# Two hybrid layers: spatial gating, forget-gate and memory attention, feed-forward blocks

A Trainium2 kernel in Tile, and a series of changes to it. Each change is traced through the code, then its result is given.

The kernel keeps the residual stream in `h` and runs `layer_a`, a feed-forward block, `layer_b` and a second feed-forward block over 512 tokens. Operands are cut into `hi` and `lo` F32R parts, and `mm3` accumulates three products of them in PSUM. In `layer_b`, `attend` walks sixteen heads as a software pipeline: at each pass it computes the logits of one head, finishes the head before it, and runs filler work from `before` and `between` at the steps named "F". `out_part` multiplies the first finished `mixed` inputs by the output weights during that walk, and the tail made by `mix_tail` adds the rest. Semaphores come from the framework, which tracks reads and writes in the order in which the code traces them; tiles of one tag share a fixed number of slots.

## The inputs

The reference program's inputs, by name, type and shape:

~~~text
x: float32 [1, 512, 1024]
mem: float32 [1, 256, 1024]
ln_mix_pre: float32 [2, 1024]
ln_mix_post: float32 [2, 1024]
ln_ffn_pre: float32 [2, 1024]
ln_ffn_post: float32 [2, 1024]
ln_mem: float32 [2, 1024]
w_mem_kv: float32 [2, 1024, 512]
w_out: float32 [2, 1024, 1024]
w_ffn_gate: float32 [2, 1024, 2816]
w_ffn_up: float32 [2, 1024, 2816]
w_ffn_down: float32 [2, 2816, 1024]
w_in_a: float32 [1, 1024, 1792]
w_spatial: float32 [1, 6, 128, 128]
b_spatial: float32 [1, 6, 128]
ln_v_g: float32 [1, 768]
ln_v_b: float32 [1, 768]
ln_shared: float32 [1024]
w_shared_kv: float32 [1024, 1548]
b_forget: float32 [12]
w_in_b: float32 [1, 1024, 1024]
~~~

## The kernel

This version passes the check below. Parts that the changes do not touch are left out, as marked.

~~~python
from contextlib import ExitStack, contextmanager
import concourse.bass as bass
import concourse.tile as tile
from concourse import mybir
from concourse._compat import with_exitstack
F32 = mybir.dt.float32
F32R = mybir.dt.float32r
BF16 = mybir.dt.bfloat16
AF = mybir.ActivationFunctionType
ALU = mybir.AluOpType
AX = mybir.AxisListType
PSUM = bass.MemoryType.PSUM
P = 128
T = 512
D = 1024
KT = 8
TB = T // P
NMEM = 256
MAIN = 768
NG = 6
HID = 22
HEADS = 12
MH = 4
RMS_EPS = 1e-6
LN_EPS = 1e-5
NEG = -1.0e30
G_MIX_PRE, G_MIX_POST, G_FFN_PRE, G_FFN_POST, G_MEM, G_SHARED = 0, 2, 4, 6, 8, 10
HALVES = ((0, 256), (256, 512))
FULL = (0, 512)
ORDER = (6, 7, 0, 1, 2, 3, 4, 5)
@with_exitstack
def hybrid(ctx: ExitStack, tc: tile.TileContext, i: dict, out: bass.AP):
    nc = tc.nc
    cp = ctx.enter_context(tc.tile_pool(name="const", bufs=1))
    ap = ctx.enter_context(tc.tile_pool(name="acts", bufs=36))
    yp = ctx.enter_context(tc.tile_pool(name="plain", bufs=12))
    tp = ctx.enter_context(tc.tile_pool(name="temps", bufs=4))
    wp = ctx.enter_context(tc.tile_pool(name="weights", bufs=4))
    sp = ctx.enter_context(tc.tile_pool(name="small", bufs=8))
    dp = ctx.enter_context(tc.tile_pool(name="rows", bufs=1, space=bass.MemoryType.DRAM))
    pp = ctx.enter_context(tc.tile_pool(name="psum", bufs=3, space=PSUM))
    n_of = {}
    last_load, last_exp, last_parts = [None], [None], [None, None]
    def name(s):
        n_of[s] = n_of.get(s, 0) + 1
        return f"{s}_{n_of[s]}"
    def act(s, dt=F32R, shape=(P, T)):
        return ap.tile(list(shape), dt, tag="a", name=name(s))
    def plain(s, shape=(P, T), dt=F32):
        return yp.tile(list(shape), dt, tag="y", name=name(s))
    def prob(s, shape=(P, T)):
        return tp.tile(list(shape), F32, tag="p", name=name(s), bufs=6)
    def temp(s, shape=(P, T), tag="t", bufs=4, dt=F32):
        return tp.tile(list(shape), dt, tag=tag, name=name(s), bufs=bufs)
    def small(s, n=4, dt=F32):
        return sp.tile([P, n], dt, tag=f"s{n}", name=name(s))
    def ps(tag, shape=(P, T), s="ps"):
        return pp.tile(list(shape), F32, tag=tag, name=name(s), bufs=2 if tag == "tr" else 3)
    V, A, PE, G = nc.vector, nc.scalar, nc.tensor, nc.gpsimd
# ... lines 60 to 74 left out
    gains = cp.tile([P, 11 * 8 + 8], F32, name="gains")
    nc.scalar.dma_start(gains, i["gains"])
    def gain(block, k):
        c = block * KT + k
        return gains[:, c : c + 1]
    ident = cp.tile([P, P], F32, name="ident")
# ... lines 81 to 84 left out
    tri = cp.tile([P, T], F32R, name="tri")
# ... lines 86 to 91 left out
    neg = cp.tile([P, T], BF16, name="neg")
    V.tensor_copy(neg, neg_f)
    avg = cp.tile([P, 1], F32, name="avg")
    V.memset(avg, 1.0 / D)
    mhalf = cp.tile([P, 4], F32, name="mhalf")
    V.memset(mhalf, -0.5)
    rms_eps = cp.tile([P, 1], F32, name="rms_eps")
    V.memset(rms_eps, RMS_EPS)
    early = cp.tile([P, 1], F32, name="early")
    A.activation(early, avg, AF.Copy, scale=2.0)
    def pair_of_parts(n=512, aside=False):
        if aside:
            return act("whi"), act("wlo")
        return (wp.tile([P, max(n, 512)], F32R, tag="hi", name=name("whi"), bufs=8)[:, :n],
                wp.tile([P, max(n, 512)], F32R, tag="lo", name=name("wlo"), bufs=8)[:, :n])
    def cut(pair, w):
        return [(pair[0][:, d : d + w], pair[1][:, d : d + w]) for d in range(0, pair[0].shape[1], w)]
    def loaded(src):
        raw = wp.tile([P, 1024], F32, tag="raw", name=name("raw"), bufs=4)
        last_load[0] = nc.sync.dma_start(raw, src)
        return raw
    def loaded_four(src):
        raw = wp.tile([P, 1024], F32, tag="raw", name=name("raw"), bufs=4)
        last_load[0] = nc.sync.dma_start(raw.rearrange("p (m c) -> p m c", m=4), src)
        return raw.rearrange("p (m k c) -> p m k c", m=4, k=2)
    def prepared(src, shape, aside=False):
        raw = wp.tile([P, 1024], F32, tag="raw", name=name("raw"), bufs=4)
# ... lines 119 to 121 left out
        return weight_parts(raw, shape, aside)
    def weight_parts(raw, shape, aside=False):
        n = shape[0] * shape[1]
        parts = []
# ... lines 126 to 129 left out
        return parts
    def moving_pair(src, aside=False):
        four = loaded_four(src)
        parts = []
# ... lines 134 to 137 left out
        return parts
    def out_weights(layer, kp, dh, aside=False):
        return moving_pair(i["w_out"][layer, 4 * dh : 4 * dh + 4, :, 256 * kp : 256 * kp + 256]
                           .rearrange("m p c -> p m c"), aside)
    def down_weights(layer, k, dh, aside=False):
        return moving_pair(i["w_down"][layer, 4 * dh : 4 * dh + 4, :, k : k + 2, :]
                           .rearrange("m p k c -> p m (k c)"), aside)
    def token_products(o, x, w, tb, start, stop):
        c = slice(tb * P, (tb + 1) * P)
        return mm3(o.rearrange("p (m c) -> p m c", c=P), (x[0][:, c], x[1][:, c]), w, start, stop)
    def mm3(o, w, x, start, stop, more=False):
        PE.matmul(o, w[0], x[0], start=start, stop=False, skip_group_check=more)
        PE.matmul(o, w[0], x[1], start=False, stop=False, skip_group_check=more)
        return PE.matmul(o, w[1], x[0], start=False, stop=stop, skip_group_check=more)
    def group(ws, xs, cols, tags, nk=KT, what="ps", after={}, lag=0):
        c0, c1 = cols
        outs = [ps(t, (P, c1 - c0), s=what) for t in tags]
        def step(b, k):
            mm3(outs[b], ws[b][k], (xs[k][0][:, c0:c1], xs[k][1][:, c0:c1]), k == 0, k == nk - 1)
# ... lines 157 to 165 left out
    def queue(blocks):
        fs, loads = [], {}
        for load, some in blocks:
            loads.setdefault(max(len(fs) - 3, 0), []).append(load)
            fs += some
        def run(n):
            for f in (*loads.get(n, ()), fs[n]):
                f()
        return [lambda n=n: run(n) for n in range(len(fs))]
    def take(pieces, n):
        some = pieces[:n]
        del pieces[:n]
        return some
    def later(src_dst):
        with tc.issue_after(last_load[0].ins):
            for dst, src in src_dst:
                nc.sync.dma_start(dst, src)
    def split(src, hi, lo, eng=None):
        last_parts[:] = A.copy(hi, src), (eng or V).tensor_sub(lo, src, hi)
    def split_aside(src, hi, lo, aside):
        if not aside:
            return split(src, hi, lo)
        A.copy(hi, src)
        A.activation(lo, hi, AF.Copy, scale=-1.0)
        G.dma_start(lo, src, accum_op=ALU.add)
    def scaled_parts(src, g, hi, lo):
        last_parts[:] = (A.activation(hi, src, AF.Copy, scale=g),
                         V.scalar_tensor_tensor(out=lo, in0=src, scalar=g, in1=hi, op0=ALU.mult, op1=ALU.subtract))
# ... lines 194 to 202 left out
    def rsqrt(dst, src, n):
        G.tensor_tensor(out=dst, in0=src, in1=mhalf[:, :n], op=ALU.pow)
    class Norm:
        def __init__(self, width=T):
            self.r4 = small("r4")
            self.acc, self.width = None, width
# ... lines 209 to 229 left out
        def sums(self, tb, cols):
            return [self.acc[:, c + tb * P : c + (tb + 1) * P] for c in range(0, T, self.width)]
        def spread(self, cols, dst=None):
            c0, c1 = cols
            rb = ps("tr", (P, c1 - c0), s="rb")
            broadcast(self.r4, range(c0 // P, c1 // P), rb, c0)
            if dst is None:
                return rb
            V.tensor_copy(dst[:, c0:c1], rb)
    class PairNorm(Norm):
        def __init__(self):
            self.r4 = small("r4")
            self.sq = {}
# ... lines 243 to 251 left out
        def sums(self, tb, cols):
            return [self.sq[0, cols][:, 0, tb * P - cols[0] : (tb + 1) * P - cols[0]]]
    h = cp.tile([P, KT, T], F32, name="h")
    rbc = cp.tile([P, T], F32, name="rbc")
    def normed_parts(block, k, cols, hi, lo):
        c0, c1 = cols
        scaled_parts(h[:, k, c0:c1], gain(block, k), hi[:, c0:c1], lo[:, c0:c1])
    def parts(s):
        return [(act(f"{s}hi"), act(f"{s}lo")) for _ in range(KT)]
    mem_kv = []
    rmem = cp.tile([P, NMEM], F32, name="rmem")
    r4m = cp.tile([P, 2], F32, name="r4m")
    def load_mem():
        tiles = [plain("mem", (P, 2, NMEM)) for _ in range(KT // 2)]
        for k2, t in enumerate(tiles):
            nc.sync.dma_start(t, i["mem"][:, 2 * k2 : 2 * k2 + 2, :])
        return tiles
# ... lines 269 to 273 left out
    def rows(j):
        return slice(64 * j, 64 * j + 64), slice(64 - 64 * j, 128 - 64 * j)
# ... lines 276 to 281 left out
    def mem_key_weights(layer):
        return [prepared(i["w_mem_k"][layer, m], (KT, P)) for m in range(2)]
    def mem_inputs(layer, memt):
        xs = []
        for k in range(KT):
            t = act("mparts", shape=(P, 2, NMEM))
            scaled_parts(memt[k // 2][:, k % 2, :], gain(G_MEM + layer, k), t[:, 0, :], t[:, 1, :])
            xs.append((t[:, 0, :], t[:, 1, :]))
        return xs
    def mem_project(layer, xs, wk):
# ... lines 292 to 319 left out
        return keys, vals
    def store(src, mixed, m):
        mixed[m] = act("mixedhi"), act("mixedlo")
        split(src, *mixed[m])
    class PairInputs:
        def __init__(self, aside):
            self.us, self.aside = [], aside
        def combine(self):
# ... lines 328 to 344 left out
    joined = {}
    def join(o, mixed, m, j):
        own, _ = rows(j)
        paired = isinstance(mixed[m], PairInputs)
# ... lines 349 to 362 left out
        def __init__(self):
            self.nmx, self.sm = small("nmx"), small("sm")
            self.p, self.tr = {}, {}
# ... lines 366 to 394 left out
        def __init__(self, layer, pr, j, q, dst):
            super().__init__()
            self.kv, self.pr, self.j, self.q, self.dst = mem_kv[layer], pr, j, q[pr], dst
            self.blocks = (0, 1)
# ... lines 399 to 407 left out
        def transpose(self, b):
            self.turn(b, [self.p[tb][:, b * P : (b + 1) * P] for tb in range(TB)])
# ... lines 410 to 417 left out
    class FoxHead(Softmax):
        TURNS = ((0,), (1, 3), (2,))
        by_scalar = (3,)
        def __init__(self, pr, j, vals, dst):
            super().__init__()
            self.pr, self.j, self.vals, self.dst = pr, j, vals, dst
            self.blocks = (0, 1, 2)
# ... lines 425 to 437 left out
        def transpose(self, b):
            self.turn(b, [self.p[tb][:, sb * P : (sb + 1) * P] for sb in self.TURNS[b] for tb in range(sb, TB)])
        def values(self, b):
# ... lines 441 to 450 left out
            if b == 2:
                return join(self.o, self.dst, self.pr, self.j)
    def attend(heads, before={}, between={}):
        steps = ("T0", "S3", "F0", "T1", "S2", "N3", "F1", "V0", "S1", "N2", "T2", "F2", "S0", "N1", "V1", "N0",
                 "F3", "V2", "F4")
        r, late = None, []
        for n, u in enumerate(list(heads) + [None]):
            more = list(between.get(n, ()))
            due = [len(more) * (x + 1) // 5 for x in range(5)]
            ahead = list(before.get(n, ()))
            done = 0
            for what in steps:
                x = int(what[1])
                if what[0] == "F":
                    for f in late + ahead[:1] + more[done : due[x]]:
                        f()
                    late, ahead = [], ahead[1:]
                    done = due[x]
                elif what[0] in "SN":
                    if u:
                        (u.logits if what[0] == "S" else u.norm)(x)
                elif r and x in r.blocks:
                    rest = (r.transpose if what[0] == "T" else r.values)(x)
                    if rest:
                        late.append(rest)
            assert not ahead
            r = u
        for f in late:
            f()
    def mem_heads(layer, q, mixed):
        heads = [MemHead(layer, pr, j, q, mixed) for pr in range(2) for j in range(2)]
        return heads
    gained, gain_row = {}, [None]
    def row_of_gains(block):
        gain_row[0] = dp.tile([KT, P], F32, name="row")
# ... lines 486 to 489 left out
    def spread_gains():
        row = gain_row[0]
        gain_row[0] = wp.tile([P, D], F32, tag="raw", name=name("raw"), bufs=4)
        nc.sync.dma_start(gain_row[0], row.rearrange("a b -> (a b)").partition_broadcast(P))
    def layer_a():
# ... lines 495 to 497 left out
        wq, raws = ([], []), [wp.tile([P, 1024], F32, tag="raw", name=name("raw"), bufs=4) for _ in range(2)]
        def query_weights(m, c0, c1):
            last_load[0] = nc.sync.dma_start(raws[m][:, c0:c1], i["w_a_q"][m][:, c0:c1])
            for c in range(c0, c1, 512):
                pair = pair_of_parts()
                split(raws[m][:, c : c + 512], *pair)
                wq[m].extend(cut(pair, P))
        def tokens(k0, k1):
            nc.sync.dma_start(h[:, k0:k1, :], i["x"][:, k0:k1, :])
            for k in range(k0, k1):
# ... lines 508 to 518 left out
        def value_block(j):
            w, o = [], []
            def load():
                for kh in range(2):
                    w.extend(prepared(i["w_a_v"][j, kh], (4, 256)))
            def piece(tk, kh):
                if kh == 0:
                    o.append(ps("lg" if (j, tk) == (0, 2) else "mm", (P, 256), s="v"))
                c = slice(tk * P, (tk + 1) * P)
                for k in range(4 * kh, 4 * kh + 4):
                    mm3(o[tk], (a[k][0][:, c], a[k][1][:, c]), w[k], k == 0, k == KT - 1)
                if kh:
                    evacs.append(lambda: evacuate(tk))
                if pre.done:
                    while evacs:
                        evacs.pop(0)()
# ... lines 535 to 539 left out
        with tc.tile_pool(name="sgu", bufs=1) as lp:
            bsp = lp.tile([P, NG, P], F32, name="bsp")
            us, wu = [], []
            def gate_block(m):
                o = []
                def load():
                    wu.append(prepared(i["w_a_u"][m], (KT, P)))
                def piece(n):
                    if n == 0:
                        o.append(ps("mm", s="u"))
                    for k in range(2 * n, 2 * n + 2):
                        mm3(o[0], wu[m][k], a[k], k == 0, k == KT - 1)
                    if n == 3:
                        us.append(plain("u"))
                        V.tensor_mul(us[m], o[0], rbc)
# ... lines 555 to 600 left out
            vrows = lp.tile([2 * NG, P], F32, name="vrows")
            vcols = lp.tile([P, 2 * NG], F32, name="vcols")
# ... lines 603 to 605 left out
            wsf = wp.tile([P, 1024], F32, tag="raw", name="wsf", bufs=4)
# ... lines 607 to 611 left out
            mv = lp.tile([P, TB, 2], F32, name="mv")
            rv = small("rv")
            def gate_inputs(m):
                while len(wu) < min(m + 2, NG):
                    wu.append(prepared(i["w_a_u"][len(wu)], (KT, P)))
                [o] = group([wu[m]], a, FULL, ["mm"])
                us.append(plain("u"))
                V.tensor_mul(us[m], o, rbc)
                A.activation(us[m], us[m], AF.Gelu_apprx_tanh)
            def stats():
                for tk in range(TB):
                    st = sp.tile([P, 3, 6], F32, tag="bn", name=name("bn"))
                    for j in range(3):
                        V.bn_stats(out=st[:, j, :], in_=vg[j, tk // 2][:, tk % 2, :])
                    V.bn_aggr(out=mv[:, tk, :], in_=st)
                V.tensor_scalar_add(rv, mv[:, :, 1], LN_EPS)
                rsqrt(rv, rv, 4)
            def normed(j):
                for tp2 in range(2):
                    vt = vg[j, tp2]
                    for n in range(2):
                        tk = 2 * tp2 + n
                        V.tensor_scalar(out=vt[:, n, :], in0=vt[:, n, :], scalar1=mv[:, tk, 0:1],
                                        scalar2=rv[:, tk : tk + 1], op0=ALU.subtract, op1=ALU.mult)
                    hi, lo = act("vhi", shape=(P, 2, 256)), act("vlo", shape=(P, 2, 256))
                    split(vt, hi, lo)
                    vp[j, tp2] = (hi, lo)
            def spatial(g):
                t = temp("s", (P, TB, P))
                for tp2 in range(2):
                    o = ps(("mm", "lg")[tp2], (P, 2, 2, P), s="s")
                    hi, lo = vp[g // 2, tp2]
                    c = slice((g % 2) * P, (g % 2 + 1) * P)
                    for n in range(2):
                        PE.matmul(o[:, n, :, :], hi[:, n, c], ws[g], start=True, stop=True)
                        PE.matmul(o[:, n, 0, :], lo[:, n, c], ws[g][:, 0, :], start=False, stop=True, skip_group_check=True)
                    two = t[:, 2 * tp2 : 2 * tp2 + 2, :]
                    A.activation(two, o[:, :, 1, :], AF.Copy, scale=vcols[:, g : g + 1])
                    V.scalar_tensor_tensor(out=two, in0=o[:, :, 0, :], scalar=vcols[:, g : g + 1], in1=two,
                                           op0=ALU.mult, op1=ALU.add)
                V.tensor_add(t, t, bsp[:, g, :].unsqueeze(1).to_broadcast([P, TB, P]))
                t2 = temp("sgu")
                V.tensor_mul(t2, t.rearrange("p a b -> p (a b)"), us[g])
                if g > 1:
                    return store(t2, mixed, g)
                pairs[1].us.append(t2)
                pairs[g].combine()
            stats()
            ws = []
            for n in range(3):
                both = wp.tile([P, 536], F32R, tag=("hi", "lo")[n % 2], name=name("ws"), bufs=8)[:, :512].rearrange(
# ... lines 663 to 685 left out
            us_out = []
            for m in range(3, NG):
                spatial(m - 3)
                gate_inputs(m)
                if m > 3:
                    us_out.append(OutSeven(0, m - 4, pairs[m - 4], m > 4))
            steps = list(out_sevens(us_out))
            for g in range(3, NG):
                spatial(g)
                for f in take(steps, 2 if g < NG - 1 else 3):
                    f()
            [ys] = steps
        return mix_tail(0, mixed, ys)
    def tail_of(xs, load, ys, eps=None, last=False):
        ws = {}
        nk = len(xs)
        def urgent(tb):
            return tc.high_priority() if tb == TB - 1 and not last else ExitStack()
        ss, v, r = small("ss", 12), small("v"), small("r")
        def tail(tb, halfway=None):
            if not ws:
                for dh in range(2):
                    for kp in range(nk // 2):
                        ws[kp, dh] = load(kp, dh, dh == 1)
            c = slice(tb, tb + 1)
            added = last and tb >= TB - 2
            final = last and tb == TB - 1
            if added:
                gained[tb] = [plain("yg") for _ in range(2)]
            two = small("two", 1) if final else None
            at = [(0, 0, 4), (1, 0, 2), (1, 2, 4)] if final else [(0, 0, 4), (1, 0, 4)]
            for n, (dh, m0, m1) in enumerate(at):
                cols, own = slice(m0 * P, m1 * P), slice(0, (m1 - m0) * P)
                o = ps("lg" if dh > m0 else "mm", s="y")
                for k in range(nk):
                    w = [part[:, m0:m1, :] for part in ws[k // 2, dh][k % 2]]
                    end = token_products(o[:, own], xs[k], w, tb, k == 0, k == nk - 1)
                y = ys[tb][dh][:, cols]
                with urgent(tb):
                    added_last = V.tensor_add(y, o[:, own], y)
                    if added and not (final and n == 2):
                        V.tensor_mul(gained[tb][dh][:, cols], y, gain_row[0][:, 512 * dh + m0 * P : 512 * dh + m1 * P])
                    junk = temp("sq", (P, T), "sq", 3, BF16)
                    one = ss[:, 3 * tb + n : 3 * tb + n + 1]
                    A.activation(junk[:, cols], y, AF.Square, scale=1.0 / 32, accum_out=one)
                    if final and n == 2:
                        log = small("log", 1)
                        A.activation(log, one, AF.Ln, bias=run)
                        A.activation(r[:, c], log, AF.Exp, scale=-0.5)
                    elif n == len(at) - 1:
                        total = V.scalar_tensor_tensor(out=v[:, c], in0=one, scalar=run, in1=eps[:, c] if eps is not None else rms_eps,
                                               op0=ALU.add, op1=ALU.add)
                    elif n:
                        V.scalar_tensor_tensor(out=two, in0=one, scalar=run, in1=eps[:, c], op0=ALU.add, op1=ALU.add)
                        run = two
                    else:
                        run = one
                if halfway and n == 0:
                    halfway()
            if final:
                cols = slice(2 * P, 4 * P)
                V.scalar_tensor_tensor(out=gained[tb][1][:, cols], in0=ys[tb][1][:, cols], scalar=r[:, c],
                                       in1=gain_row[0][:, 6 * P :], op0=ALU.mult, op1=ALU.mult)
                for k0, k1 in ((0, 1), (1, 4), (4, 6)):
                    y = gained[tb][k0 // 4][:, k0 % 4 * P : ((k1 - 1) % 4 + 1) * P]
                    A.activation(y, y, AF.Copy, scale=r[:, c])
                return end, added_last
            with urgent(tb):
                rsqrt(r[:, c], v[:, c], 1)
                for y in gained[tb] if added else ys[tb]:
                    A.activation(y, y, AF.Copy, scale=r[:, c])
            return end, added_last
        return tail, ys
    def turned(ys, k, tbs, out):
        for n, tb in enumerate(tbs):
            row_turned(ys[tb], k, out[:, n * P : (n + 1) * P])
    def row_turned(y, k, out):
        PE.transpose(out, y[k // 4][:, k % 4 * P : (k % 4 + 1) * P], ident)
    def residual(o, k, cols, post):
        c0, c1 = cols
        V.scalar_tensor_tensor(out=h[:, k, c0:c1], in0=o, scalar=gain(post, k), in1=h[:, k, c0:c1],
                               op0=ALU.mult, op1=ALU.add)
    def out_part(layer, mixed):
        ys = [[None] * 2 for _ in range(TB)]
        def block(dh):
            w, o = [], []
            def load():
                for kp in range(2):
                    w.extend(out_weights(layer, kp, dh))
            def piece(tb, n):
                if n == 0:
                    o.append(ps("mm", s="y"))
                for k in range(2 * n, 2 * n + 2):
                    token_products(o[tb], mixed[ORDER[k]], w[k], tb, k == 0, k == 3)
                if n == 1:
                    ys[tb][dh] = plain("y")
                    A.copy(ys[tb][dh], o[tb])
            return load, [lambda tb=tb, n=n: piece(tb, n) for tb in range(TB) for n in range(2)]
        return ys, [block(dh) for dh in range(2)]
    class OutSeven:
        def __init__(self, layer, kp, inputs, spare):
            self.inputs = inputs
            src = lambda dh, x: (i["w_out"][layer, 4 * dh : 4 * dh + 4, :, 256 * kp + P * x : 256 * kp + P * x + P]
                                 .rearrange("m p c -> p m c"))
            if spare:
                some = [plain("wo").rearrange("p (m c) -> p m c", m=4) for _ in range(4)]
                for n, a in enumerate(some):
                    last_load[0] = nc.sync.dma_start(a, src(n // 2, n % 2))
            else:
                raws = [loaded_four(i["w_out"][layer, 4 * dh : 4 * dh + 4, :, 256 * kp : 256 * kp + 256]
                                    .rearrange("m p c -> p m c")) for dh in range(2)]
                some = [r[:, :, x, :] for r in raws for x in range(2)]
            self.a11, self.a12, self.r1, self.a22 = some
            self.r3 = prob("r3").rearrange("p (m c) -> p m c", m=4)
            last_load[0] = nc.sync.dma_start(self.r3, src(0, 0))
            G.dma_start(self.r3, src(1, 0), accum_op=ALU.add)
            G.dma_start(self.r1, src(1, 1), accum_op=ALU.add)
# ... lines 803 to 814 left out
    def out_sevens(us):
        ys = [[None] * 2 for _ in range(TB)]
        def to(tb, dh):
            ys[tb][dh] = plain("y")
            return ys[tb][dh]
        chain, other = [ps("tr", s="oc") for _ in range(2)], [ps("mm", s="ol") for _ in range(2)]
        some = [prob("p7") for _ in range(2)]
        def both(outs, n, done, start=False):
            ws = [u.weights(n) for u in us]
            for x, o in enumerate(outs):
                for u, w in zip(us, ws):
                    u.product(o, x, n, w, start and u is us[0], u is us[-1])
                with tc.high_priority():
                    done(x)
        def leave(x):
            A.copy(to(x, 0), other[x])
        yield lambda: both(other, 7, lambda x: A.activation(some[x], other[x], AF.Copy, scale=-1.0), True)
        yield lambda: both(chain, 1, lambda x: A.copy(other[x], chain[x]), True)
        yield lambda: both(other, 2, leave)
        yield lambda: both(chain, 6, lambda x: A.copy(other[x], chain[x]))
        yield lambda: both(other, 4, lambda x: V.tensor_sub(to(x, 1), some[x], other[x]))
        yield lambda: both(chain, 5, lambda x: V.tensor_sub(to(x + 2, 1), some[x], chain[x]))
        yield lambda: both(chain, 3, lambda x: A.copy(to(x + 2, 0), chain[x]))
        yield ys
    def mix_tail(layer, mixed, ys):
        return tail_of([mixed[k] for k in ORDER[4:]], lambda kp, dh, aside: out_weights(layer, 2 + kp, dh, aside), ys)
    def boundary(phase, post, pre, nnorm, dst, block, evac, scaled=None):
        tail, ys = phase
        h0, h1 = HALVES
        xs = {} if scaled is not None else [None] * KT
        def turn(half, pairs):
            cols = HALVES[half]
            c0, c1 = cols
            for j in pairs:
                tr = ps("tr", s="yt")
                for x in range(2):
                    turned(ys, 2 * j + x, (2 * half, 2 * half + 1), tr[:, 256 * x : 256 * x + 256])
                for x in range(2):
                    if scaled is None and half == 0:
                        xs[2 * j + x] = act("xshi"), act("xslo")
                    residual(tr[:, 256 * x : 256 * x + 256], 2 * j + x, cols, post)
                    if scaled is None:
                        normed_parts(pre, 2 * j + x, cols, *xs[2 * j + x])
                if scaled is not None:
                    scaled[j, half] = plain("hs", (P, 2, 256))
                    for x in range(2):
                        A.activation(scaled[j, half][:, x, :], h[:, 2 * j + x, c0:c1], AF.Copy,
                                     scale=gain(pre, 2 * j + x))
                    xs[j, half] = pair_parts("xs", scaled[j, half])
                nnorm.pair(j, cols)
        def inputs(half):
            if scaled is not None:
                return [tuple(t[:, k % 2, :] for t in xs[k // 2, half]) for k in range(KT)]
            c0, c1 = HALVES[half]
            return [tuple(t[:, c0:c1] for t in xs[k]) for k in range(KT)]
        tail(0)
        phase_parts = tuple(last_parts)
        tail(1)
        with behind(phase_parts):
            ws = [block(n, n >= 2) for n in range(4)]
        tail(2)
        turn(0, range(2))
        tail(3, lambda: turn(0, (2,)))
        turn(0, (3,))
        outs = group(ws, inputs(0), h0, ["mm", "lg"] * 2, lag=3,
                     after={3: lambda: turn(1, range(2)), 5: lambda: turn(1, range(2, 4)),
                            6: lambda: nnorm.finish(h0, "mm")})
        def give(done):
            nnorm.spread(h0, dst)
            evac(done, h0)
        outs = group(ws[:2], inputs(1), h0, ["mm", "lg"], after={1: lambda done=outs: give(done)})
        nnorm.finish(h1)
        outs += group(ws[2:], inputs(1), h0, ["mm", "lg"])
        def close():
            nnorm.spread(h1, dst)
            evac(outs, h1)
        return xs, close
    def pair_parts(s, src, room=None):
        hi, lo = room or [act(f"{s}{n}", shape=(P, 2, 256)) for n in ("hi", "lo")]
        split(src, hi, lo)
        return hi, lo
    def combined(xs, scaled, xp):
        t3, d2, t4 = [], [], []
        for j in range(2):
            b11, b12, b21, b22 = (scaled[x] for x in ((j, 0), (j, 1), (j + 2, 0), (j + 2, 1)))
            V.tensor_sub(b11, b11, b12)
            V.tensor_sub(b12, b22, b12)
            t3.append(pair_parts("t3", b12))
            V.scalar_tensor_tensor(out=b22, in0=b11, scalar=-1.0, in1=b22, op0=ALU.mult, op1=ALU.subtract)
            d2.append(pair_parts("d2", b22))
            V.scalar_tensor_tensor(out=b21, in0=b22, scalar=-1.0, in1=b21, op0=ALU.mult, op1=ALU.subtract)
            t4.append([xp.tile([P, 2, 256], F32R, tag="t4", name=name("t4")) for _ in range(2)])
            split_aside(b21, *t4[j], True)
        def end():
            for j in range(2):
                split_aside(scaled[j, 0], *xs[j, 1], True)
        halves = lambda pairs: [tuple(t[:, x, :] for t in p) for p in pairs for x in range(2)]
        quadrant = lambda j, half: halves([xs[j, half], xs[j + 1, half]])
        return (quadrant(0, 0), halves(t3), quadrant(2, 0), halves(d2), halves(t4), quadrant(2, 1), quadrant(0, 1)), end
    class Seven:
        def __init__(self, xs, src, tag, rows):
            self.xs, self.rows = xs, rows
            w1, w2 = loaded(src(0)), loaded(src(1))
            self.a = [w[:, d : d + 512] for w in (w1, w2) for d in (0, 512)]
            self.x, self.p = ps(tag, s="x"), ps(tag, (P, 256), s="a")
            self.q = ps(tag, (P, 256), s="e")
            self.s1, self.s2 = prob("s1"), prob("s2")
        def parts(self, src):
            pair = pair_of_parts()
            split(src, *pair)
            return pair
        def sums(self):
# ... lines 927 to 933 left out
            V.tensor_add(a12, a11, a12)
        def product(self, o, w, n, more=False):
            for k, w in enumerate(cut(w, P)):
                mm3(o, w, self.xs[n][k], k == 0 and not more, k == KT // 2 - 1, more)
        def run(self, what):
# ... lines 939 to 956 left out
            else:
                self.product(self.q, self.parts(self.s3), 1)
                A.copy(s2[:, right], self.q)
        def end(self):
            left, right = (slice(*c) for c in HALVES)
            s1, s2 = self.s1, self.s2
# ... lines 963 to 995 left out
    def feed_forward(layer, phase, xp, meanwhile=None):
# ... lines 997 to 1023 left out
        class Inner:
            def __init__(self, aside):
                self.aside, self.u = aside, {}
            def __call__(self, row, u):
# ... lines 1028 to 1030 left out
            def combine(self, u0, u1):
                left, right = (slice(*c) for c in HALVES)
                first = tp.tile([P, 2, 256], F32R, tag="acc", name=name("b11"), bufs=2)
# ... lines 1034 to 1045 left out
        class DownSeven:
            def __init__(self, k, spare):
                if spare:
                    self.a = [plain("wd").rearrange("p (m c) -> p m c", m=4) for _ in range(4)]
                    for n, a in enumerate(self.a):
                        last_load[0] = nc.sync.dma_start(
                            a, i["w_down"][layer, 4 * (n // 2) : 4 * (n // 2) + 4, :, k + n % 2, :].rearrange("m p c -> p m c"))
                else:
                    raws = []
                    for dh in range(2):
                        raw = wp.tile([P, 1024], F32, tag="raw", name=name("raw"), bufs=4)
                        last_load[0] = nc.sync.dma_start(
                            raw.rearrange("p (m c) -> p m c", m=4),
                            i["w_down"][layer, 4 * dh : 4 * dh + 4, :, k : k + 2, :].rearrange("m p k c -> p m (k c)"))
                        raws.append(raw.rearrange("p (m k c) -> p m k c", m=4, k=2))
                    self.a = [r[:, :, x, :] for r in raws for x in range(2)]
            def sums(self, pair):
# ... lines 1063 to 1070 left out
                self.w.update({5: a21, 6: a11, 7: s3})
            def parts(self, src, aside=False):
                pair = pair_of_parts()
                split_aside(src, *(t.rearrange("p (m c) -> p m c", m=4) for t in pair), aside)
                return pair
            def weights(self, n):
# ... lines 1077 to 1083 left out
                return w
            def product(self, outs, n, start, stop):
                w = self.weights(n)
                for x, o in enumerate(outs):
# ... lines 1088 to 1091 left out
        def down_sevens(us, pairs):
            def put(x, to):
# ... lines 1094 to 1096 left out
                return some
            def both(outs, n):
                ws = [u.weights(n) for u in us]
                for x, o in enumerate(outs):
                    for u, w in zip(us, ws):
                        end = u.one(o, x, n, w, False, u is b)
                return end
# ... lines 1104 to 1136 left out
        fs = [(act("fhi"), act("flo")) for _ in range(2)]
        def first(n, aside):
            return prepared(i["w_up" if n % 2 else "w_gate"][layer, n // 2], (KT, P), aside)
        def evac_first(outs, cols):
            for m in range(2):
                hidden(outs[2 * m], outs[2 * m + 1], fs[m], cols)
# ... lines 1143 to 1184 left out
    def layer_b(phase, fp):
# ... lines 1186 to 1196 left out
        first = (6, 7, 0, 1)
        def evac_first(outs, cols):
            for m, o in zip(first, outs):
                queries(m, o, cols)
# ... lines 1201 to 1210 left out
        split_vals = [fp.tile([P, TB, 2, 2, 64], F32R, name=f"vals{n}") for n in range(2)]
# ... lines 1212 to 1215 left out
        def key_block(m):
            w, o = [], []
            def load():
                w.extend(prepared(i["w_k"][m], (KT, P)))
            def piece(n):
                if n == 0:
                    o.append(ps("mm", s="k"))
                for k in range(2 * n, 2 * n + 2):
                    mm3(o[0], w[k], s_act[k], k == 0, k == KT - 1)
                if n == 3:
                    keys.append(act("k", F32))
                    V.tensor_mul(keys[m], o[0], rbc)
            return load, [lambda n=n: piece(n) for n in range(4)]
        def fsmall(s, dt=F32):
            return sp.tile([P, TB, HEADS], dt, tag="fs", name=name(s), bufs=10)
        wf = wp.tile([P, KT, HEADS], F32, tag="wf", name="wf", bufs=1)
        bf = cp.tile([P, HEADS], F32, name="bf")
        later([(wf, i["w_f"]), (bf, i["b_f"].partition_broadcast(P))])
        z, sums = fsmall("z"), {}
        def value_block(j):
            w, o = [], []
            width = 256 + (0 if j else HEADS)
            def load():
                for kh in range(2):
                    if j:
                        w.extend(prepared(i["w_v"][j, kh], (4, 256)))
                        continue
                    raw = loaded(i["w_v"][j, kh]).rearrange("p (a b) -> p a b", b=256)
                    for x in range(0, 4, 2):
                        pair = [t.rearrange("p (a b) -> p a b", a=2) for t in pair_of_parts(2 * width)]
                        k = 4 * kh + x
                        split(raw[:, x : x + 2, :], *(t[:, :, :256] for t in pair))
                        split(wf[:, k : k + 2, :], *(t[:, :, 256:] for t in pair))
                        w.extend(tuple(t[:, y, :] for t in pair) for y in range(2))
            def piece(tk, kh):
                if kh == 0:
                    o.append(ps("mm", (P, width), s="v"))
                c = slice(tk * P, (tk + 1) * P)
                for k in range(4 * kh, 4 * kh + 4):
                    mm3(o[tk], (s_act[k][0][:, c], s_act[k][1][:, c]), w[k], k == 0, k == KT - 1)
                if kh:
                    if tk % 2 == 0:
                        vals[j, tk // 2] = plain("vf", (P, 2, 256))
                    A.activation(vals[j, tk // 2][:, tk % 2, :], o[tk][:, :256], AF.Copy, scale=r4b[:, tk : tk + 1])
                    if j == 0:
                        V.scalar_tensor_tensor(out=z[:, tk, :], in0=o[tk][:, 256:], scalar=r4b[:, tk : tk + 1], in1=bf,
                                               op0=ALU.mult, op1=ALU.add)
# ... lines 1263 to 1279 left out
        def cumulate():
# ... lines 1281 to 1287 left out
            cc = sums["cc"] = tp.tile([P, T], F32R, tag="acc", name="cc", bufs=2)
# ... lines 1289 to 1297 left out
        def pair_split(pr):
            pair["q"], pair["k"] = pair_of_parts(), pair_of_parts()
            split(qs[pr], *pair["q"])
            split(keys[pr], *pair["k"])
        def head_parts(u, n):
            own, other = rows(u.j)
            qc, kc = qcs[n % 2], kcs[n % 2]
            u.parts = qa, qc, ka, kc = act("qa"), qc, act("ka"), kc
            (qh, ql), (kh, kl) = pair["q"], pair["k"]
            for dst, src in ((qa[own, :], qh), (qa[other, :], ql), (ka[own, :], kh), (ka[other, :], kh),
                             (qc[:64, :], qh), (kc[:64, :], kl)):
                nc.sync.dma_start(dst.bitcast(F32), src[own, :].bitcast(F32))
            cc = sums["cc"]
            nc.sync.dma_start(qc[66:68, :].bitcast(F32), cc[n : n + 33 : 32, :].bitcast(F32))
            nc.sync.dma_start(kc[64:66, :].bitcast(F32), cc[64 + n : 64 + n + 33 : 32, :].bitcast(F32))
        heads, before = mem_heads(1, qm, mixed), {}
        for n in range(HEADS):
            pr, j = divmod(n, 2)
            u = FoxHead(pr, j, split_vals[pr % 2], mixed)
            def values(u=u):
                for t2 in range(2):
                    src = vals[u.pr // 2, t2][:, :, (u.pr % 2) * P : (u.pr % 2 + 1) * P]
                    dst = u.vals[:, 2 * t2 : 2 * t2 + 2]
                    split(src.rearrange("p a (b c) -> p a b c", b=2), dst[:, :, :, 0, :], dst[:, :, :, 1, :])
            make = lambda u=u, n=n: head_parts(u, n)
            before[len(heads) - 1] = [make] if j else [lambda pr=pr: pair_split(pr), make, values]
            heads.append(u)
        ys, outs = out_part(1, mixed)
        more = queue(outs)
        between = {n: take(fill, c) for n, c in enumerate((5, 5, 5, 5, 4, 4, 4, 4, 3, 3, 3, 3))}
        between[1].insert(4, forget)
        between[2].insert(3, cumulate)
        for n, c in zip(range(12, 17), (2, 3, 3, 4, 4)):
            between[n] = take(more, c)
        assert not fill and not more
        attend(heads, before, between)
        return mix_tail(1, mixed, ys)
    phase = layer_a()
    def memory():
        xs = mem_inputs(1, load_mem())
        yield
        mem_kv.append(mem_project(1, xs, mem_key_weights(1)))
        yield
    with tc.tile_pool(name="ffn0", bufs=4) as xp:
        phase = feed_forward(0, phase, xp, memory())
    with tc.tile_pool(name="fox", bufs=1) as fp:
        phase = layer_b(phase, fp)
    with tc.tile_pool(name="ffn1", bufs=4) as xp:
        tail, ys = feed_forward(1, phase, xp)
    def give_added(tb, order, tags, queues=(nc.sync,), end=None, held={}):
        c = (tb * P, (tb + 1) * P)
        for n, some in enumerate(order):
            tr = ps(tags[n], (P, len(some), P), s="yt")
            k0, k1 = some[0], some[-1] + 1
            with behind([end] if end else ()):
                for x, k in enumerate(some):
                    row_turned(gained[tb], k, tr[:, x, :])
            with behind(held.get(n, ())):
# ... lines 1356 to 1383 left out
def kernel(**inputs):
# ... lines 1385 to 1420 left out
    aps = {n[3:]: nc.dram_tensor(n, a.shape, mybir.dt.from_np(a.dtype), kind="ExternalInput").ap()
           for n, a in arrays.items()}
    out = nc.dram_tensor("out", (P, KT, T), F32, kind="ExternalOutput").ap()
# ... lines 1424 to 1429 left out
~~~

## The check

Each version is built for the chip and then run in the instruction-level simulator with its race detector on. The run must end, and the outputs must be finite and agree with the reference within bounds. A version can fail by a data race (a PSUM bank conflict among them), a semaphore race, a deadlock, NaN or inf, wrong values, a read of memory that it has not written, or a refusal by the build. The simulator fills memory that was never written with NaN and refuses most reads of bytes that still belong to an earlier tile. Tile gives a tile its slot at its first write; tiles of one tag take their slots in the order in which the code first writes them, while other ready work may be reordered; a deadlock over slots is found when the kernel is built.

## Change 1, to the kernel above

~~~diff
--- before.py
+++ after.py
@@ -634,7 +634,7 @@
                         V.tensor_scalar(out=vt[:, n, :], in0=vt[:, n, :], scalar1=mv[:, tk, 0:1],
                                         scalar2=rv[:, tk : tk + 1], op0=ALU.subtract, op1=ALU.mult)
                     hi, lo = act("vhi", shape=(P, 2, 256)), act("vlo", shape=(P, 2, 256))
-                    split(vt, hi, lo)
+                    split_aside(vt, hi, lo, j > 0)
                     vp[j, tp2] = (hi, lo)
             def spatial(g):
                 t = temp("s", (P, TB, P))
@@ -695,7 +695,7 @@
                 for f in take(steps, 2 if g < NG - 1 else 3):
                     f()
             [ys] = steps
-        return mix_tail(0, mixed, ys)
+        return mix_tail(0, mixed, ys, 4)
     def tail_of(xs, load, ys, eps=None, last=False):
         ws = {}
         nk = len(xs)
@@ -765,22 +765,22 @@
         c0, c1 = cols
         V.scalar_tensor_tensor(out=h[:, k, c0:c1], in0=o, scalar=gain(post, k), in1=h[:, k, c0:c1],
                                op0=ALU.mult, op1=ALU.add)
-    def out_part(layer, mixed):
+    def out_part(layer, mixed, nk):
         ys = [[None] * 2 for _ in range(TB)]
         def block(dh):
             w, o = [], []
             def load():
-                for kp in range(2):
+                for kp in range(nk // 2):
                     w.extend(out_weights(layer, kp, dh))
             def piece(tb, n):
                 if n == 0:
                     o.append(ps("mm", s="y"))
                 for k in range(2 * n, 2 * n + 2):
-                    token_products(o[tb], mixed[ORDER[k]], w[k], tb, k == 0, k == 3)
-                if n == 1:
+                    token_products(o[tb], mixed[ORDER[k]], w[k], tb, k == 0, k == nk - 1)
+                if n == nk // 2 - 1:
                     ys[tb][dh] = plain("y")
                     A.copy(ys[tb][dh], o[tb])
-            return load, [lambda tb=tb, n=n: piece(tb, n) for tb in range(TB) for n in range(2)]
+            return load, [lambda tb=tb, n=n: piece(tb, n) for tb in range(TB) for n in range(nk // 2)]
         return ys, [block(dh) for dh in range(2)]
     class OutSeven:
         def __init__(self, layer, kp, inputs, spare):
@@ -836,8 +836,9 @@
         yield lambda: both(chain, 5, lambda x: V.tensor_sub(to(x + 2, 1), some[x], chain[x]))
         yield lambda: both(chain, 3, lambda x: A.copy(to(x + 2, 0), chain[x]))
         yield ys
-    def mix_tail(layer, mixed, ys):
-        return tail_of([mixed[k] for k in ORDER[4:]], lambda kp, dh, aside: out_weights(layer, 2 + kp, dh, aside), ys)
+    def mix_tail(layer, mixed, ys, nk):
+        return tail_of([mixed[k] for k in ORDER[nk:]],
+                       lambda kp, dh, aside: out_weights(layer, nk // 2 + kp, dh, aside), ys)
     def boundary(phase, post, pre, nnorm, dst, block, evac, scaled=None):
         tail, ys = phase
         h0, h1 = HALVES
@@ -889,9 +890,9 @@
             nnorm.spread(h1, dst)
             evac(outs, h1)
         return xs, close
-    def pair_parts(s, src, room=None):
-        hi, lo = room or [act(f"{s}{n}", shape=(P, 2, 256)) for n in ("hi", "lo")]
-        split(src, hi, lo)
+    def pair_parts(s, src, aside=False):
+        hi, lo = [act(f"{s}{n}", shape=(P, 2, 256)) for n in ("hi", "lo")]
+        split_aside(src, hi, lo, aside)
         return hi, lo
     def combined(xs, scaled, xp):
         t3, d2, t4 = [], [], []
@@ -899,9 +900,9 @@
             b11, b12, b21, b22 = (scaled[x] for x in ((j, 0), (j, 1), (j + 2, 0), (j + 2, 1)))
             V.tensor_sub(b11, b11, b12)
             V.tensor_sub(b12, b22, b12)
-            t3.append(pair_parts("t3", b12))
+            t3.append(pair_parts("t3", b12, aside=True))
             V.scalar_tensor_tensor(out=b22, in0=b11, scalar=-1.0, in1=b22, op0=ALU.mult, op1=ALU.subtract)
-            d2.append(pair_parts("d2", b22))
+            d2.append(pair_parts("d2", b22, aside=True))
             V.scalar_tensor_tensor(out=b21, in0=b22, scalar=-1.0, in1=b21, op0=ALU.mult, op1=ALU.subtract)
             t4.append([xp.tile([P, 2, 256], F32R, tag="t4", name=name("t4")) for _ in range(2)])
             split_aside(b21, *t4[j], True)
@@ -1322,16 +1323,16 @@
             make = lambda u=u, n=n: head_parts(u, n)
             before[len(heads) - 1] = [make] if j else [lambda pr=pr: pair_split(pr), make, values]
             heads.append(u)
-        ys, outs = out_part(1, mixed)
+        ys, outs = out_part(1, mixed, 6)
         more = queue(outs)
         between = {n: take(fill, c) for n, c in enumerate((5, 5, 5, 5, 4, 4, 4, 4, 3, 3, 3, 3))}
         between[1].insert(4, forget)
         between[2].insert(3, cumulate)
-        for n, c in zip(range(12, 17), (2, 3, 3, 4, 4)):
+        for n, c in zip(range(12, 17), (4, 5, 5, 5, 5)):
             between[n] = take(more, c)
         assert not fill and not more
         attend(heads, before, between)
-        return mix_tail(1, mixed, ys)
+        return mix_tail(1, mixed, ys, 6)
     phase = layer_a()
     def memory():
         xs = mem_inputs(1, load_mem())
~~~

The change runs six of the eight layer-1 output products inside `attend` instead of four, leaving two for `mix_tail`, and makes the `lo` parts of `vt` for `j > 0` and of `t3` and `d2` through `split_aside`. Two things are to be checked: whether each `mixed[ORDER[k]]` is stored before the piece in `between` that reads it, and whether each `lo` is complete before the matmuls that read it.

`heads` holds four memory heads and then twelve `FoxHead` entries, so the two heads of pr 3 have indices 10 and 11. In pass 12 of `attend`, `r` is head 11, with j = 1. Its `values(2)` calls `join` at step "V2", which stands after "F3", and what `join` returns runs in "F4". By `own, _ = rows(j)` this head owns partitions 64 to 127 of `joined[3]`.

`between[12]` has four pieces, so `due` is [0, 1, 2, 3, 4]. Each token block now has three pieces, and "F3" runs the third, `piece(0, 2)`. It reads k = 4 and k = 5, which are `mixed[2]` and `mixed[3]`. `mixed[2]` was joined in pass 10. `mixed[3]` has no earlier write, so no wait covers it, and the matmuls read bytes that still belong to an earlier tile of `acts`.

In `split_aside`, `A.activation` and then `G.dma_start` write `lo`, both traced before the matmuls, which wait for them; that place holds. The early read of `mixed[3]` is refused, and a chip would multiply stale data.

Verdict: it reads memory that it has not written, or goes out of bounds.

Result: the version read memory that it had not written, or went out of bounds.

~~~text
RuntimeError: Attempt to read data for sbuf tensor mixedhi_16_8850 (id: 1509) accessed memory that's potentially conflicting with
  - slo_2_7265 (line 48, id: 1229)
~~~

## Change 2, to the kernel above

~~~diff
--- before.py
+++ after.py
@@ -634,7 +634,7 @@
                         V.tensor_scalar(out=vt[:, n, :], in0=vt[:, n, :], scalar1=mv[:, tk, 0:1],
                                         scalar2=rv[:, tk : tk + 1], op0=ALU.subtract, op1=ALU.mult)
                     hi, lo = act("vhi", shape=(P, 2, 256)), act("vlo", shape=(P, 2, 256))
-                    split(vt, hi, lo)
+                    split_aside(vt, hi, lo, j > 0)
                     vp[j, tp2] = (hi, lo)
             def spatial(g):
                 t = temp("s", (P, TB, P))
@@ -695,7 +695,7 @@
                 for f in take(steps, 2 if g < NG - 1 else 3):
                     f()
             [ys] = steps
-        return mix_tail(0, mixed, ys)
+        return mix_tail(0, mixed, ys, 4)
     def tail_of(xs, load, ys, eps=None, last=False):
         ws = {}
         nk = len(xs)
@@ -765,22 +765,22 @@
         c0, c1 = cols
         V.scalar_tensor_tensor(out=h[:, k, c0:c1], in0=o, scalar=gain(post, k), in1=h[:, k, c0:c1],
                                op0=ALU.mult, op1=ALU.add)
-    def out_part(layer, mixed):
+    def out_part(layer, mixed, nk):
         ys = [[None] * 2 for _ in range(TB)]
         def block(dh):
             w, o = [], []
             def load():
-                for kp in range(2):
+                for kp in range(nk // 2):
                     w.extend(out_weights(layer, kp, dh))
             def piece(tb, n):
                 if n == 0:
                     o.append(ps("mm", s="y"))
                 for k in range(2 * n, 2 * n + 2):
-                    token_products(o[tb], mixed[ORDER[k]], w[k], tb, k == 0, k == 3)
-                if n == 1:
+                    token_products(o[tb], mixed[ORDER[k]], w[k], tb, k == 0, k == nk - 1)
+                if n == nk // 2 - 1:
                     ys[tb][dh] = plain("y")
                     A.copy(ys[tb][dh], o[tb])
-            return load, [lambda tb=tb, n=n: piece(tb, n) for tb in range(TB) for n in range(2)]
+            return load, [lambda tb=tb, n=n: piece(tb, n) for tb in range(TB) for n in range(nk // 2)]
         return ys, [block(dh) for dh in range(2)]
     class OutSeven:
         def __init__(self, layer, kp, inputs, spare):
@@ -836,8 +836,9 @@
         yield lambda: both(chain, 5, lambda x: V.tensor_sub(to(x + 2, 1), some[x], chain[x]))
         yield lambda: both(chain, 3, lambda x: A.copy(to(x + 2, 0), chain[x]))
         yield ys
-    def mix_tail(layer, mixed, ys):
-        return tail_of([mixed[k] for k in ORDER[4:]], lambda kp, dh, aside: out_weights(layer, 2 + kp, dh, aside), ys)
+    def mix_tail(layer, mixed, ys, nk):
+        return tail_of([mixed[k] for k in ORDER[nk:]],
+                       lambda kp, dh, aside: out_weights(layer, nk // 2 + kp, dh, aside), ys)
     def boundary(phase, post, pre, nnorm, dst, block, evac, scaled=None):
         tail, ys = phase
         h0, h1 = HALVES
@@ -889,9 +890,9 @@
             nnorm.spread(h1, dst)
             evac(outs, h1)
         return xs, close
-    def pair_parts(s, src, room=None):
-        hi, lo = room or [act(f"{s}{n}", shape=(P, 2, 256)) for n in ("hi", "lo")]
-        split(src, hi, lo)
+    def pair_parts(s, src, aside=False):
+        hi, lo = [act(f"{s}{n}", shape=(P, 2, 256)) for n in ("hi", "lo")]
+        split_aside(src, hi, lo, aside)
         return hi, lo
     def combined(xs, scaled, xp):
         t3, d2, t4 = [], [], []
@@ -899,9 +900,9 @@
             b11, b12, b21, b22 = (scaled[x] for x in ((j, 0), (j, 1), (j + 2, 0), (j + 2, 1)))
             V.tensor_sub(b11, b11, b12)
             V.tensor_sub(b12, b22, b12)
-            t3.append(pair_parts("t3", b12))
+            t3.append(pair_parts("t3", b12, aside=True))
             V.scalar_tensor_tensor(out=b22, in0=b11, scalar=-1.0, in1=b22, op0=ALU.mult, op1=ALU.subtract)
-            d2.append(pair_parts("d2", b22))
+            d2.append(pair_parts("d2", b22, aside=True))
             V.scalar_tensor_tensor(out=b21, in0=b22, scalar=-1.0, in1=b21, op0=ALU.mult, op1=ALU.subtract)
             t4.append([xp.tile([P, 2, 256], F32R, tag="t4", name=name("t4")) for _ in range(2)])
             split_aside(b21, *t4[j], True)
@@ -1322,16 +1323,16 @@
             make = lambda u=u, n=n: head_parts(u, n)
             before[len(heads) - 1] = [make] if j else [lambda pr=pr: pair_split(pr), make, values]
             heads.append(u)
-        ys, outs = out_part(1, mixed)
+        ys, outs = out_part(1, mixed, 6)
         more = queue(outs)
-        between = {n: take(fill, c) for n, c in enumerate((5, 5, 5, 5, 4, 4, 4, 4, 3, 3, 3, 3))}
+        between = {n: take(fill, c) for n, c in enumerate((4,) * 11 + (3, 1))}
         between[1].insert(4, forget)
         between[2].insert(3, cumulate)
-        for n, c in zip(range(12, 17), (2, 3, 3, 4, 4)):
-            between[n] = take(more, c)
+        for n, c in zip(range(12, 17), (2, 5, 5, 6, 6)):
+            between[n] = between.get(n, []) + take(more, c)
         assert not fill and not more
         attend(heads, before, between)
-        return mix_tail(1, mixed, ys)
+        return mix_tail(1, mixed, ys, 6)
     phase = layer_a()
     def memory():
         xs = mem_inputs(1, load_mem())
~~~

The change runs six layer-1 output products inside `attend`, respaces `fill` and `more` over `between`, and makes some `lo` parts through `split_aside`. Two things are to be checked: whether `mixed[2]` and `mixed[3]` are stored before the first piece with `n == 2` runs, and whether the `hi` and `lo` slots of tag bufs 8 can be freed in order for both blocks' six weight pairs.

Head 11 is the j = 1 `FoxHead` of pr 3 and is `r` in pass 12 of `attend`. Its "V2" step calls `join`, and "F4" runs `late` before any piece. `between[12]` holds one `fill` entry and two of `more`, so `due` is [0, 1, 1, 2, 3]: "F3" runs `piece(0, 0)` and "F4" runs `piece(0, 1)`, which stop at k = 3. The first piece with `n == 2` is the third of `more`, in "F0" of pass 13. `mixed[2]` was joined in pass 10 and `mixed[3]` in pass 12, so both precede it.

Each `load` makes six pairs, and `queue` puts the second block's load before entry 12 - 3 = 9, in pass 14. The first block then holds six of eight slots. The other two, from the last `pair_split`, have their last readers in `head_parts` of head 15, at "F0" of that pass, so two new pairs take them. The next four wait for `w[0]` to `w[3]` of the first block, last read by entries 9 and 10. Those matmuls need no second-block weight, so no circle forms.

The slower `fill` has 48 entries, as many as three value blocks of eight pieces and six key blocks of four. Queued in order of need, these must reach 12, 16, 28, 32, 44 and 48 before passes 3, 5, 7, 9, 11 and 13, where the six `pair_split` calls run; the new counts reach 12, 20, 28, 36, 44 and 48.

Verdict: it passes the check.

Result: the version passed the check.

## Change 3, on top of change 2

~~~diff
--- before.py
+++ after.py
@@ -776,11 +776,11 @@
                 if n == 0:
                     o.append(ps("mm", s="y"))
                 for k in range(2 * n, 2 * n + 2):
-                    token_products(o[tb], mixed[ORDER[k]], w[k], tb, k == 0, k == nk - 1)
-                if n == nk // 2 - 1:
+                    token_products(o[tb], mixed[ORDER[k]], w[k], tb, k == 0, k == 3)
+                if n == 1:
                     ys[tb][dh] = plain("y")
                     A.copy(ys[tb][dh], o[tb])
-            return load, [lambda tb=tb, n=n: piece(tb, n) for tb in range(TB) for n in range(nk // 2)]
+            return load, [lambda tb=tb, n=n: piece(tb, n) for tb in range(TB) for n in range(2)]
         return ys, [block(dh) for dh in range(2)]
     class OutSeven:
         def __init__(self, layer, kp, inputs, spare):
~~~

The change makes `piece` in `out_part` stop after four products and lists two pieces per token block, while `load` and `mix_tail` keep `nk` of six. Two things are to be checked: whether every `k` of `ORDER` is multiplied into `ys` exactly once across `out_part` and `mix_tail`, and whether the counts given to `take` leave `more` empty at the assert.

`ORDER` is (6, 7, 0, 1, 2, 3, 4, 5). `piece` runs k from `2 * n` to `2 * n + 1`, and n is now only 0 or 1, so `out_part` multiplies k = 0 to 3: `mixed[6]`, `mixed[7]`, `mixed[0]` and `mixed[1]`. At `n == 1` the sum is copied to `ys[tb][dh]`. `mix_tail(1, mixed, ys, 6)` passes `ORDER[6:]`, which gives `mixed[4]` and `mixed[5]` with the weights of kp = 3. `load` still makes `w[4]` and `w[5]`, but no matmul reads them. The products of `mixed[2]` and `mixed[3]`, two of eight, enter no `ys[tb][dh]`.

`more` now has 2 blocks of 4 token blocks with 2 pieces, 16 entries. The counts 2, 5, 5, 6, 6 add up to 24, but `take` slices and so stops at the end: it returns 2, 5, 5, 4 and 0 pieces. `more` is empty, and `assert not fill and not more` passes.

The kernel therefore builds and runs to its end, and every token's layer-1 mixing output lacks a quarter of its 1024-wide contraction. The normalization in the tail cannot restore those terms.

Verdict: it gives wrong values.

Result: the version gave wrong values.

~~~text
output 0 (1, 512, 1024): relative error 3.170e-01 (under 2e-2 is asked for); farthest at (0, 339, 404): -1.1296013593673706 for -4.658396244049072
~~~

## Change 4, on top of change 2

~~~diff
--- before.py
+++ after.py
@@ -634,7 +634,7 @@
                         V.tensor_scalar(out=vt[:, n, :], in0=vt[:, n, :], scalar1=mv[:, tk, 0:1],
                                         scalar2=rv[:, tk : tk + 1], op0=ALU.subtract, op1=ALU.mult)
                     hi, lo = act("vhi", shape=(P, 2, 256)), act("vlo", shape=(P, 2, 256))
-                    split_aside(vt, hi, lo, j > 0)
+                    split(vt, hi, lo)
                     vp[j, tp2] = (hi, lo)
             def spatial(g):
                 t = temp("s", (P, TB, P))
@@ -890,9 +890,9 @@
             nnorm.spread(h1, dst)
             evac(outs, h1)
         return xs, close
-    def pair_parts(s, src, aside=False):
-        hi, lo = [act(f"{s}{n}", shape=(P, 2, 256)) for n in ("hi", "lo")]
-        split_aside(src, hi, lo, aside)
+    def pair_parts(s, src, room=None):
+        hi, lo = room or [act(f"{s}{n}", shape=(P, 2, 256)) for n in ("hi", "lo")]
+        split(src, hi, lo)
         return hi, lo
     def combined(xs, scaled, xp):
         t3, d2, t4 = [], [], []
@@ -900,9 +900,9 @@
             b11, b12, b21, b22 = (scaled[x] for x in ((j, 0), (j, 1), (j + 2, 0), (j + 2, 1)))
             V.tensor_sub(b11, b11, b12)
             V.tensor_sub(b12, b22, b12)
-            t3.append(pair_parts("t3", b12, aside=True))
+            t3.append(pair_parts("t3", b12))
             V.scalar_tensor_tensor(out=b22, in0=b11, scalar=-1.0, in1=b22, op0=ALU.mult, op1=ALU.subtract)
-            d2.append(pair_parts("d2", b22, aside=True))
+            d2.append(pair_parts("d2", b22))
             V.scalar_tensor_tensor(out=b21, in0=b22, scalar=-1.0, in1=b21, op0=ALU.mult, op1=ALU.subtract)
             t4.append([xp.tile([P, 2, 256], F32R, tag="t4", name=name("t4")) for _ in range(2)])
             split_aside(b21, *t4[j], True)
~~~

The change returns the `vt`, `t3` and `d2` parts from `split_aside` to `split` and gives `pair_parts` its `room` argument back, leaving the six-product `out_part` in place. Two things are to be checked: whether every call of `pair_parts` fits the restored signature, and whether `split` reads `b12` and `b22` with the values that `t3` and `d2` need.

The printed calls of `pair_parts` are `pair_parts("xs", scaled[j, half])`, `pair_parts("t3", b12)` and `pair_parts("d2", b22)`. Each passes two positional arguments, and the diff removes `aside=True` from the two that had it. `room` is then `None`, so `room or [...]` makes a fresh `hi` and `lo` pair from `act`, and `split` fills it. The signature fits.

In `combined`, `V.tensor_sub(b12, b22, b12)` makes the `t3` value while `b22` is still original. `split` reads that `b12` twice, in `A.copy(hi, src)` and in the subtraction `lo = src - hi`, and no later line of the loop writes `b12`. The next line rewrites `b22` with the `d2` value, and only after it does `split` read `b22`. The following line writes `b21` and merely reads `b22`.

The subtraction reads `hi`, so it waits for the ScalarE copy; products traced later wait for both parts. For `vt`, `split(vt, hi, lo)` stands after both `V.tensor_scalar` writes of the tile, so it too reads finished values. The parts sum to their sources.

Verdict: it passes the check.

Result: the version passed the check.

## Change 5, to the kernel above

This one passes the check and is taken as given; a later change starts from it.

~~~diff
--- before.py
+++ after.py
@@ -696,7 +696,7 @@
                     f()
             [ys] = steps
         return mix_tail(0, mixed, ys)
-    def tail_of(xs, load, ys, eps=None, last=False):
+    def tail_of(xs, load, ys, eps=None, last=False, skip=0):
         ws = {}
         nk = len(xs)
         def urgent(tb):
@@ -717,9 +717,10 @@
             for n, (dh, m0, m1) in enumerate(at):
                 cols, own = slice(m0 * P, m1 * P), slice(0, (m1 - m0) * P)
                 o = ps("lg" if dh > m0 else "mm", s="y")
-                for k in range(nk):
+                k0 = skip if tb < 2 else 0
+                for k in range(k0, nk):
                     w = [part[:, m0:m1, :] for part in ws[k // 2, dh][k % 2]]
-                    end = token_products(o[:, own], xs[k], w, tb, k == 0, k == nk - 1)
+                    end = token_products(o[:, own], xs[k], w, tb, k == k0, k == nk - 1)
                 y = ys[tb][dh][:, cols]
                 with urgent(tb):
                     added_last = V.tensor_add(y, o[:, own], y)
@@ -767,21 +768,25 @@
                                op0=ALU.mult, op1=ALU.add)
     def out_part(layer, mixed):
         ys = [[None] * 2 for _ in range(TB)]
+        held = {}
         def block(dh):
-            w, o = [], []
+            w, o = [], {}
             def load():
                 for kp in range(2):
                     w.extend(out_weights(layer, kp, dh))
+                held[dh] = out_weights(layer, 2, dh, True)
+                w.extend(held[dh])
             def piece(tb, n):
+                last = 2 if tb < 2 else 1
                 if n == 0:
-                    o.append(ps("mm", s="y"))
+                    o[tb] = ps("mm", s="y")
                 for k in range(2 * n, 2 * n + 2):
-                    token_products(o[tb], mixed[ORDER[k]], w[k], tb, k == 0, k == 3)
-                if n == 1:
+                    token_products(o[tb], mixed[ORDER[k]], w[k], tb, k == 0, k == 2 * last + 1)
+                if n == last:
                     ys[tb][dh] = plain("y")
                     A.copy(ys[tb][dh], o[tb])
-            return load, [lambda tb=tb, n=n: piece(tb, n) for tb in range(TB) for n in range(2)]
-        return ys, [block(dh) for dh in range(2)]
+            return load, [lambda tb=tb, n=n: piece(tb, n) for tb in (2, 3, 0, 1) for n in range(3 if tb < 2 else 2)]
+        return ys, [block(dh) for dh in range(2)], held
     class OutSeven:
         def __init__(self, layer, kp, inputs, spare):
             self.inputs = inputs
@@ -836,8 +841,12 @@
         yield lambda: both(chain, 5, lambda x: V.tensor_sub(to(x + 2, 1), some[x], chain[x]))
         yield lambda: both(chain, 3, lambda x: A.copy(to(x + 2, 0), chain[x]))
         yield ys
-    def mix_tail(layer, mixed, ys):
-        return tail_of([mixed[k] for k in ORDER[4:]], lambda kp, dh, aside: out_weights(layer, 2 + kp, dh, aside), ys)
+    def mix_tail(layer, mixed, ys, held={}):
+        def load(kp, dh, aside):
+            if kp == 0 and held:
+                return held[dh]
+            return out_weights(layer, 2 + kp, dh, aside)
+        return tail_of([mixed[k] for k in ORDER[4:]], load, ys, skip=2 if held else 0)
     def boundary(phase, post, pre, nnorm, dst, block, evac, scaled=None):
         tail, ys = phase
         h0, h1 = HALVES
@@ -1322,16 +1331,16 @@
             make = lambda u=u, n=n: head_parts(u, n)
             before[len(heads) - 1] = [make] if j else [lambda pr=pr: pair_split(pr), make, values]
             heads.append(u)
-        ys, outs = out_part(1, mixed)
+        ys, outs, held = out_part(1, mixed)
         more = queue(outs)
-        between = {n: take(fill, c) for n, c in enumerate((5, 5, 5, 5, 4, 4, 4, 4, 3, 3, 3, 3))}
+        between = {n: take(fill, c) for n, c in enumerate((5,) + (4,) * 10 + (3,))}
         between[1].insert(4, forget)
         between[2].insert(3, cumulate)
-        for n, c in zip(range(12, 17), (2, 3, 3, 4, 4)):
+        for n, c in zip(range(12, 17), (3, 4, 4, 4, 5)):
             between[n] = take(more, c)
         assert not fill and not more
         attend(heads, before, between)
-        return mix_tail(1, mixed, ys)
+        return mix_tail(1, mixed, ys, held)
     phase = layer_a()
     def memory():
         xs = mem_inputs(1, load_mem())
~~~

## Change 6, to the kernel above

~~~diff
--- before.py
+++ after.py
@@ -889,9 +889,9 @@
             nnorm.spread(h1, dst)
             evac(outs, h1)
         return xs, close
-    def pair_parts(s, src, room=None):
-        hi, lo = room or [act(f"{s}{n}", shape=(P, 2, 256)) for n in ("hi", "lo")]
-        split(src, hi, lo)
+    def pair_parts(s, src, aside=False):
+        hi, lo = [act(f"{s}{n}", shape=(P, 2, 256)) for n in ("hi", "lo")]
+        split_aside(src, hi, lo, aside)
         return hi, lo
     def combined(xs, scaled, xp):
         t3, d2, t4 = [], [], []
@@ -899,9 +899,9 @@
             b11, b12, b21, b22 = (scaled[x] for x in ((j, 0), (j, 1), (j + 2, 0), (j + 2, 1)))
             V.tensor_sub(b11, b11, b12)
             V.tensor_sub(b12, b22, b12)
-            t3.append(pair_parts("t3", b12))
+            t3.append(pair_parts("t3", b12, aside=True))
             V.scalar_tensor_tensor(out=b22, in0=b11, scalar=-1.0, in1=b22, op0=ALU.mult, op1=ALU.subtract)
-            d2.append(pair_parts("d2", b22))
+            d2.append(pair_parts("d2", b22, aside=True))
             V.scalar_tensor_tensor(out=b21, in0=b22, scalar=-1.0, in1=b21, op0=ALU.mult, op1=ALU.subtract)
             t4.append([xp.tile([P, 2, 256], F32R, tag="t4", name=name("t4")) for _ in range(2)])
             split_aside(b21, *t4[j], True)
~~~

The change replaces the `room` argument of `pair_parts` by `aside` and makes the `t3` and `d2` parts in `combined` with ScalarE and an accumulating GpSimd DMA. Two things are to be checked: whether the DMA adds `src` to `lo` only after the negated `hi` is there, and whether `b12` and `b22` keep their values until that DMA has read them.

With `aside=True`, `split_aside` traces `A.copy(hi, src)`, then `A.activation(lo, hi, AF.Copy, scale=-1.0)`, then `G.dma_start(lo, src, accum_op=ALU.add)`. The activation reads `hi`, and the DMA both reads and writes `lo`, so each has a tracked dependency on the line before it, and the GpSimd queue waits for the activation before it issues the DMA. The Trainium skill's page "DMA: Bandwidth & Descriptors" allows accumulation on this path only and says that another DMA write to the same bytes is lost if it lands between the accumulate's read and its write. The next access of `lo` is a product, which waits for the DMA's completion. `lo` becomes `src - hi`, the same remainder as before.

`b12` is last written by `V.tensor_sub(b12, b22, b12)`, before its parts are made. `b22` is last written by the `scalar_tensor_tensor` just above its parts; the next one writes `b21` and only reads `b22`. The second value of `j` uses other keys of `scaled`, and `end` reads only `scaled[j, 0]`, which is `b11`. A slot of `plain` is released after all accessors, the DMA among them, so both sources stay intact until they are read.

Verdict: it passes the check.

Result: the version passed the check.

## Change 7, on top of change 5

~~~diff
--- before.py
+++ after.py
@@ -1340,7 +1340,7 @@
             between[n] = take(more, c)
         assert not fill and not more
         attend(heads, before, between)
-        return mix_tail(1, mixed, ys, held)
+        return mix_tail(1, mixed, ys)
     phase = layer_a()
     def memory():
         xs = mem_inputs(1, load_mem())
~~~

The change calls `mix_tail` for layer 1 without `held`, so its tail loads all its weights itself and uses `skip=0`, while `out_part` stays as it was. Two things are to be checked: whether the products of `ORDER[4]` and `ORDER[5]` enter `ys` exactly once for every `tb`, and whether the tiles in `held` are released in time for the tail's own loads.

In `out_part`, `last` is 2 for `tb < 2`, so `ys[0]` and `ys[1]` already hold k = 0 to 5, including `mixed[ORDER[4]]` and `mixed[ORDER[5]]`, which are `mixed[2]` and `mixed[3]`. Now `mix_tail(1, mixed, ys)` sees the default `held={}`, so `skip` is 0 and `k0` is 0 for every `tb`. The tail multiplies all of `ORDER[4:]`, which begins with `mixed[2]` and `mixed[3]`, and `V.tensor_add(y, o[:, own], y)` adds this to `ys`. For `tb` 2 and 3, which stopped at k = 3, each product enters once. For `tb` 0 and 1 these two enter twice.

The tiles in `held` are eight `act` tiles, read as `w[4]` and `w[5]` by pieces with `n == 2`. The last of these is the final entry of `more`, in pass 16 of `attend`, before the tail is traced. Those matmuls need none of the tail's tiles, so the slots come free, and the tail's own eight `act` tiles for `dh == 1` fit in 36.

Nothing blocks the run, and tokens 0 to 255 carry two doubled products into the normalization and the residual.

Verdict: it gives wrong values.

Result: the version gave wrong values.

~~~text
output 0 (1, 512, 1024): relative error 1.304e-01 (under 2e-2 is asked for); farthest at (0, 114, 759): 2.332634925842285 for 4.23866081237793
~~~

## Change 8, on top of change 2

~~~diff
--- before.py
+++ after.py
@@ -634,7 +634,7 @@
                         V.tensor_scalar(out=vt[:, n, :], in0=vt[:, n, :], scalar1=mv[:, tk, 0:1],
                                         scalar2=rv[:, tk : tk + 1], op0=ALU.subtract, op1=ALU.mult)
                     hi, lo = act("vhi", shape=(P, 2, 256)), act("vlo", shape=(P, 2, 256))
-                    split_aside(vt, hi, lo, j > 0)
+                    split(vt, hi, lo)
                     vp[j, tp2] = (hi, lo)
             def spatial(g):
                 t = temp("s", (P, TB, P))
~~~

The change makes the `vhi` and `vlo` parts in `normed` with `split` for every `j`, in place of `split_aside` for `j > 0`. Two things are to be checked: whether `hi` and `lo` in `vp` still sum to the normalized `vt` when `spatial` multiplies them, and whether the instructions that `split` records in `last_parts` suit the later `behind(phase_parts)`.

For every `j`, `split(vt, hi, lo)` stands after the two `V.tensor_scalar` instructions that normalize both halves of `vt`. `A.copy(hi, src)` rounds to F32R, and `tensor_sub` writes `src - hi` to `lo`, the value that the negated copy plus the accumulating DMA gave. `spatial` reads the pair from `vp[g // 2, tp2]`: the `hi` matmul has `start=True` over both halves of `ws[g]`, and the `lo` matmul adds to `o[:, n, 0, :]` with `start=False`. The PSUM page of the Trainium skill says that such a write accumulates where the bits are set, and the `hi` matmul of the same `n` has just set them. Both matmuls wait for their part.

`split` now overwrites `last_parts` also for j = 1 and j = 2. `spatial(4)` reads `vp[2, tp2]`, so `normed(2)` comes before it in code. `spatial(5)` comes later and, since `g > 1`, ends in `store`, whose `split` replaces both entries. `phase_parts = tuple(last_parts)` is taken in `boundary` after `tail(0)`, later still. No instruction of `normed` reaches `behind(phase_parts)`, so that ordering is unchanged.

Verdict: it passes the check.

Result: the version passed the check.
